# A change to a kernel

A Trainium2 kernel in raw Bass. Each change is traced through the code before it is run; then its result is given, and at the end why.

## The inputs

From the reference program:

~~~python
D_MODEL = 1024
BATCH = 1
SEQ = 256
DEPTH = 2
HEAD_DIM = 64
HGRN_WIDTH = D_MODEL // 4
HGRN_HEADS = HGRN_WIDTH // HEAD_DIM
HGRN_KEY_DIM = HEAD_DIM
HGRN_VAL_DIM = HEAD_DIM
HGRN_KEY_WIDTH = HGRN_HEADS * HGRN_KEY_DIM
HGRN_CHUNK = 64
ATTN_WIDTH = 3 * D_MODEL // 8
ATTN_HEADS = ATTN_WIDTH // HEAD_DIM
DILATED_PAIRS = ((128, 1), (512, 4), (2048, 16))
ATTN_BLOCK = 128
NUM_BUCKETS = 32
MAX_DISTANCE = 2048
SSM_WIDTH = D_MODEL - HGRN_WIDTH - ATTN_WIDTH
SSM_HEADS = SSM_WIDTH // HEAD_DIM
SSM_GROUPS = 2
SSM_STATE = 128
SSM_CONV = 4
SSM_CHUNK = 64
SSM_CONV_CH = SSM_WIDTH + 2 * SSM_GROUPS * SSM_STATE
MIX_WIDTH = HGRN_WIDTH + ATTN_WIDTH + SSM_WIDTH
IN_SIZES = (HGRN_KEY_WIDTH, HGRN_KEY_WIDTH, HGRN_WIDTH, HGRN_WIDTH, ATTN_WIDTH, ATTN_WIDTH, ATTN_WIDTH, SSM_WIDTH, SSM_CONV_CH, SSM_HEADS)
IN_COLS = 2 * HGRN_KEY_WIDTH + 2 * HGRN_WIDTH + 3 * ATTN_WIDTH + SSM_WIDTH + SSM_CONV_CH + SSM_HEADS
PEER_HEADS = 8
PEER_NKEYS = 128
PEER_DKEY = 128
def setup_inputs(seed=0):
    out = dict(first_inputs(seed))
    for name, value in second_inputs(seed + 1).items():
        if name != "x":
            out[name + "_2"] = value
    return out
def setup_inputs(seed=0):
    import zlib
    import numpy as np
    out = dict(_drawn_inputs(seed))
    spreads = {}
    factors = {'hgrn_norm_w': 6.446,
     'q_norm_w': 8.0,
     'k_norm_w': 8.0,
     'rel_bias': 3.554,
     'ssm_d': 5.503,
     'ssm_norm_w': 3.073,
     'ffn_norm_w': 8.0,
     'peer_w_query': 2.682,
     'peer_sub_keys': 2.692,
     'peer_down': 2.978,
     'peer_up': 2.681,
     'norm_mix_2': 4.598,
     'norm_ffn_2': 2.954,
     'norm_final_2': 8.21,
     'rg_conv_b_2': 3.059,
     'rg_b_a_2': 29.031,
     'rg_b_x_2': 22.028,
     'nsa_b_gate_2': 64.0,
     'nsa_pe_k_2': 64.0,
     'nsa_pe_v_2': 64.0}
    for name, (base, spread) in spreads.items():
        noise = np.random.default_rng([zlib.crc32(name.encode()), seed]).standard_normal(out[name].shape)
        drawn = base * np.exp(spread * noise) if base else spread * noise
        out[name] = jnp.asarray(drawn.astype(out[name].dtype))
    for name, factor in factors.items():
        out[name] = (out[name] * factor).astype(out[name].dtype)
    return out
~~~

## The kernel

This version passes the check below. Parts that the changes do not touch are left out, as marked.

~~~python
from contextlib import ExitStack
import numpy as np
import concourse.bass as bass
from concourse import mybir
F32 = mybir.dt.float32
U32 = mybir.dt.uint32
U8 = mybir.dt.uint8
ALU = mybir.AluOpType
ACT = mybir.ActivationFunctionType
AX = mybir.AxisListType
P = 128
T = 256
TT = T // P
D = 1024
KD = D // P
# ... lines 16 to 43 left out
HEAD_AT = tuple(4 * g + i for half in range(2) for i in range(4) for g in (2 * half, 2 * half + 1))
# ... lines 45 to 52 left out
TILES = TILES0 + TILES1 + TILES2
GBUF = 4
# ... lines 55 to 68 left out
LAST_PAIRS = GBUF
# ... lines 70 to 114 left out
def program(nc, I, out):
    ctx = ExitStack()
    with ctx:
        def sb(n, s, d=F32):
            return ctx.enter_context(nc.sbuf_tensor(n, s, d))
        ring = sb("weight_ring", [P, SLOTS * SLOT])
        X = sb("residual", [P, TT, D])
# ... lines 122 to 139 left out
        picked = sb("choice_by_pair", [P, 2, TILES])
# ... lines 141 to 156 left out
        at = Places()
# ... lines 158 to 161 left out
        MIX = at(TT, D)
# ... lines 163 to 197 left out
        XN = at4(TT, D)
        JUNK = at4(TT, D)
# ... lines 200 to 210 left out
        PAIR = at4(GBUF, 2 * D)
        ACC, GX = at4(3, D), at4(2, D)
# ... lines 213 to 216 left out
        at4 = Places(NKEYS * DT_TOK + 2 * 2 * D)
        QT = at4(PH, T)
        at5 = Places(2 * TT * D)
        YG, RG_Y, XR, RG_R, RG_I, RG_T, RG_V, RG_A = (at5(KD, T) for _ in range(8))
        rt = at5(8, 8)
        at6 = Places(2 * TT * D)
# ... lines 223 to 231 left out
        OA = at6(TT, D)
# ... lines 233 to 243 left out
        nrow = at6(48 + D)
# ... lines 245 to 249 left out
        at7 = Places(2 * TT * D)
# ... lines 251 to 264 left out
        SST = stat[:, 0:24]
# ... lines 266 to 315 left out
        pair_loaded = [ctx.enter_context(nc.semaphore(f"pair_loaded{i}")) for i in range(GBUF)]
# ... lines 317 to 322 left out
        def _(sp):
# ... lines 324 to 337 left out
            def mixer_loads():
                sp.dma_start(TOEP, bass.AP(tensor=toep_dram.tensor, offset=0, ap=[[1, P], [384, AH], [1, T]])).then_inc(
                    S["toeplitz_loaded"], 16)
                sp.dma_start(sel[0:SH, :, :], I["c_sel"]).then_inc(S["sel_loaded"], 16)
# ... lines 342 to 388 left out
            hybrid_block = [lambda b: I["dense_h"][0, b], lambda b: I["dense_h"][1, b]]
            x = I["x"].rearrange("b (t p) d -> p (b t) d", p=P)
            sp.dma_start(X[:, 0, :], x[:, 0, :]).then_inc(rows_loaded[0], 16)
            sp.dma_start(X[:, 1, :], x[:, 1, :]).then_inc(rows_loaded[1], 16)
            sp.dma_start(ident[:], I["c_ident"]).then_inc(first_loaded, 16)
            block(0, 0, hybrid_block[0])
            for dst, name in ((lball, "lower_bounds_in"), (arena[:, 30300:31324].rearrange("p (l t) -> p l t", t=P), "c_masks"),
                              (causal, "c_causal"), (anti, "c_anti"), (iota, "c_iota")):
                sp.dma_start(dst[:], I[name]).then_inc(const_loaded, 16)
            sp.dma_start(arena[0:NUM_BUCKETS + 1, 31600:31600 + AH], I["rel_bias_aug"]).then_inc(const_loaded, 16)
            sp.dma_start(arena[0:NUM_BUCKETS + 1, 31700:31700 + 384], I["c_bucket"]).then_inc(const_loaded, 16)
# ... lines 400 to 405 left out
            rg_block = lambda b: I["dense_rg"][b]
            nsa_block = lambda b: I["dense_nsa"][b]
            mixer_loads()
            dense(0, hybrid_block[0])
            peer(0, lambda i: I["experts"][0, i], hybrid_block[1])
# ... lines 411 to 414 left out
            peer(1, lambda i: I["experts"][1, i], rg_block)
            sp.wait_ge(S["back_turned"], TT)
            enter(2)
            for dst, name in ((ncol, "cols_nsa"), (nrow, "rows_nsa"), (ZC[:, :, 2, 0:32], "pe_nsa"), (W2, "w2_nsa"), (dcon, "c_distance"),
                              (valid, "c_valid")):
                src = I[name].partition_broadcast(P) if name == "rows_nsa" else I[name]
                sp.dma_start(dst, src).then_inc(S["nsa_loaded"], 16)
            dense(2, rg_block)
            stream(2, lambda i: I["mlp"][0, i], nsa_block)
            enter(3)
            dense(3, nsa_block)
            stream(3, lambda i: I["mlp"][1, i])
# ... lines 427 to 432 left out
        def _(pe):
# ... lines 434 to 529 left out
            def stream():
# ... lines 531 to 553 left out
                def products(p):
                    a = [act_c[:, (2 * p + j) % 4, tt * P:(tt + 1) * P] for tt in range(TT) for j in range(2)]
                    b = [mlp_buffer(2 * p + j)[:, D + c * 512:D + (c + 1) * 512] for j in range(2) for c in range(2)]
# ... lines 557 to 930 left out
            for r in range(32):
                for w in range(2):
                    for half in range(2):
                        p0 = 64 * half
                        last = mm(bank[2 * w + half][64 * w:64 * w + 64, 0:45].rearrange("p (c n) -> p c n", n=NC), w1[p0:p0 + 64, w, r, :],
# ... lines 936 to 941 left out
            def cmp_out():
                pe.wait_ge(S["cmp_act"], 4)
                for half in range(2):
                    mm(bank[4][64 * half:64 * half + 64, 0:30], W2[0:64], HID[0:64, half, :], start=True, stop=True)
# ... lines 946 to 949 left out
            def nsa_scores(n, br):
# ... lines 951 to 961 left out
                for tt in range(TT):
                    for half in range(2):
                        p0 = 64 * half
                        q = Q8[p0:p0 + 64, n, tt * P:(tt + 1) * P]
                        if br == 0:
                            o = bank[half][:, tt * P:tt * P + (tt + 1) * P]
                            kk = KS[p0:p0 + 64, n // 4, 0:(tt + 1) * P]
                        else:
                            o = bank[half][:, tt * (NC + P):NC + P + tt * (T + NC)]
# ... lines 971 to 1011 left out
                last.then_inc(S["nsa_turned"], 1)
            def nsa_values(h):
                g = HEAD_AT[h] // 4
                x = (g % 2) * 2 + g // 2
                pe.wait_ge(S["nsa_PT"], h + 1)
                if h >= 2:
                    pe.wait_ge(S["nsa_copied"], h - 1)
                o = bank[6 + h % 2][:, 0:390].rearrange("p (n d) -> p n d", n=6)
                for tt in range(TT):
                    for br in range(2):
                        for j in range(tt + 1):
                            mm(o[:, 2 * br + tt, :], PTN[:, h % 2, br * 512 + (tt + j) * P:br * 512 + (tt + j + 1) * P],
                               VS[:, br, j, g, :], start=j == 0, stop=j == tt)
                    last = mm(o[:, 4 + tt, :], PTN[0:NC, h % 2, tt * 512 + 384:tt * 512 + 512], VC[0:NC, x, :], start=True, stop=True)
                last.then_inc(S["nsa_product"], 1)
            for p in range(NH // 2):
                if p + 1 < NH // 2:
                    nsa_scores(p + 1, 0)
                if p == 0:
                    query_tile(0)
                nsa_turn(2 * p)
                if p:
                    nsa_values(2 * p - 1)
                if p + 1 < NH // 2:
                    nsa_scores(p + 1, 1)
                nsa_turn(2 * p + 1)
                if p:
                    heads_turn(p - 1)
                nsa_values(2 * p)
                if 0 < p < 4:
                    query_tile(p)
                if p >= 4:
                    early_out(p - 4)
            nsa_values(NH - 1)
            out_bank = lambda tt, c: bank[4 + 2 * ((7 + c) % 2) + tt][:]
            late = range(KD // 2, KD - 1)
            pe.wait_ge(S["nsa_copied"], NH - 1)
            pe.wait_ge(S["mix_T"], KD - 1)
            for c in range(2):
                out_part(0, c, late, out_bank(0, c), True, False)
            heads_turn(KD - 1)
            pe.wait_ge(S["nsa_copied"], NH)
            out_part(1, 0, late, out_bank(1, 0), True, False)
            pe.wait_ge(S["mix_T"], KD)
            for c in range(2):
                out_part(0, c, (KD - 1,), out_bank(0, c), False, True).then_inc(S["proj_done"], 1)
            out_part(1, 1, late, out_bank(1, 1), True, False)
            for c in range(2):
                out_part(1, c, (KD - 1,), out_bank(1, c), False, True).then_inc(S["proj_done"], 1)
            stream()
        @block.gpsimd
        def _(pool):
            for l in range(DEPTH):
                enter(l)
                pool.wait_ge(S["norm_hidden"], 8)
                for n, (t0, t1) in enumerate(((GT0, T), (GT1, GT0))):
                    tokens, times = t1 - t0, P // (t1 - t0)
                    nc.gpsimd.tensor_copy(REPEATED[:, n].rearrange("p k (r t) -> p k r t", t=tokens),
                                          HT[:, :, t0:t1].unsqueeze(2).broadcast_to([P, KD, times, tokens])).then_inc(
                                              S["rows_repeated"], 1)
                def move(batch):
                    half = TILES0 // 2
                    pool.wait_ge(S["pack_ready"], batch + 1)
                    for h in range(2):
                        c = batch * TILES0 + h * half
                        pool.dma_start(picked[64 * h:64 * h + 64, :, batch * half:(batch + 1) * half],
                                       pack[GT0 - P:P, :, c:c + half]).then_inc(pack_moved, 16)
                def gather(j):
                    if j == MOVE_AT:
                        move(1)
                        for h in range(4):
                            pool.dma_start(picked[32 * h:32 * h + 32, :, TILES0:TILES0 + TILES1],
                                           pack[GT1 - P:GT0 - P, :, h * TILES1:(h + 1) * TILES1]).then_inc(pack_moved, 16)
                    if MOVE_AT < j <= MOVE_AT + 16:
                        h = j - MOVE_AT - 1
                        pool.dma_start(picked[8 * h:8 * h + 8, :, TILES0 + TILES1:TILES],
                                       pack[GT2 - P:GT1 - P, :, h * TILES2:(h + 1) * TILES2]).then_inc(pack_moved, 16)
                    if j == TILES0 // 2:
                        pool.wait_ge(pack_moved, 16 * (24 * l + 24))
                    if j >= GBUF:
# ... lines 1092 to 1100 stand in the diff
                    nc.gpsimd.tensor_tensor(HACT[:, s, 0:g], LATE[:, s % 3, 0:g], HACT[:, s, 0:g], ALU.mult).then_inc(S["late_gated"], 1)
                move(0)
                pool.wait_ge(pack_moved, 16 * (24 * l + 2))
                j = GBUF + sum(ROUTE_TILES) + 3
                for n in range(j):
                    gather(n)
                for s in range(HALF, NKEYS):
                    if s > CUT[0]:
                        late(s)
                    if s in LATE_TILES:
                        gather(j)
                        j += 1
                for j in range(j, TILES):
                    gather(j)
            for section in range(DEPTH, DEPTH + 2):
                enter(section)
                x = [X[:, tt, c * 512:(c + 1) * 512] for tt in range(TT) for c in range(2)]
                pool.wait_ge(S["hidden_act"], STEPS_MLP + 1)
                nc.gpsimd.tensor_tensor(x[0], x[0], OUT1, ALU.add).then_inc(S["out_summed"], 1)
                pool.wait_ge(S["out_parts"], 1)
                nc.gpsimd.tensor_tensor(x[2], x[2], OUT2[:, 0, :], ALU.add).then_inc(S["out_summed"], 1)
                pool.wait_ge(S["out_parts"], 2)
                nc.gpsimd.tensor_tensor(x[3], x[3], OUT2[:, 1, :], ALU.add).then_inc(S["out_summed"], 1)
        @block.scalar
        def _(act):
            A = nc.scalar.activation
            def norm_tile(count, tt, added=None):
                for c in range(2):
                    if added is None:
                        act.wait_ge(rows_loaded[tt], 16)
                    else:
                        act.wait_ge(added, 2 * tt + c + 1)
                    A(JUNK[:, tt, c * 512:(c + 1) * 512], X[:, tt, c * 512:(c + 1) * 512], ACT.Square,
                      accum_out=SST[:, 16 + 2 * tt + c:17 + 2 * tt + c]).then_inc(S["norm_squares"], 1)
                act.wait_ge(S["norm_mean"], count * TT + tt + 1)
                A(SST[:, 4 + tt:5 + tt], SST[:, 2 + tt:3 + tt], ACT.Sqrt).then_inc(S["norm_root"], 1)
            def norm(count, added=None):
                for tt in range(TT):
                    norm_tile(count, tt, added)
            def root_ahead():
                A(stat[:, 254:255], stat[:, 253:254], ACT.Sqrt)
            def norm_added():
                act.wait_ge(S["out_added"], 1)
                act.sem_inc(S["proj_out_act"], 2)
                norm(1, S["out_added"])
            def out_half(b, dst, half=0, **kw):
                act.wait_ge(S["proj_done"], 2 * b + 1 + half)
                A(dst, bank[4 + 2 * (b % 2) + half][:, 0:dst.free_size()], ACT.Copy, **kw).then_inc(S["proj_out_act"], 1)
            act.dma_start(pcols[:], I["cols_h"].rearrange("l p c -> p l c")).then_inc(cols_loaded, 16)
            for l in range(DEPTH):
                act.dma_start(prows[:, l, :], I["rows_h"][l].partition_broadcast(P)).then_inc(params_loaded, 16)
            act.dma_start(pdts[:, :, 0:2], I["dts_h"].rearrange("l h c -> h l c")).then_inc(params_loaded, 16)
            act.dma_start(subks[:], I["subk_h"].rearrange("l p n -> p l n")).then_inc(params_loaded, 16)
            act.dma_start(rcol[:], I["cols_rg"]).then_inc(params_loaded, 16)
            act.wait_ge(one_ready, 1)
            root_ahead()
            def hybrid(l):
                pdt = pdts[:, l, :]
                if l == 0:
                    norm(0)
                    act.wait_ge(bounds_done, 2)
                    A(lball[:], lball[:], ACT.Exp).then_inc(bounds_exp, 1)
                out_half(0, QC, scale=HD ** -0.5)
                act.wait_ge(S["proj_done"], 2)
                A(GE, bank[5][:], ACT.Exp, scale=-1.0).then_inc(S["gate_exp"], 1)
                act.wait_ge(S["forget_ready"], 1)
                A(LC, LC, ACT.Ln).then_inc(S["log_forget"], 1)
                for lv in range(8):
                    act.wait_ge(S["level_exponent"], lv + 1)
                    A(EX[:, lv, :], EX[:, lv, :], ACT.Exp).then_inc(S["level_decay"], 1)
                out_half(1, XC[:, 0:2, :].rearrange("p a b -> p (a b)"))
                out_half(2, XC[:, 4:6, :].rearrange("p a b -> p (a b)"))
                act.wait_ge(params_loaded, 80)
                A(pdt[:, 2:3], pdt[:, 1:2], ACT.Exp).then_inc(S["a_exp"], 1)
                act.wait_ge(S["dt_bent"], 1)
                A(tmp2[0:SH, :], tmp1[0:SH, :], ACT.Exp).then_inc(S["dt_exp"], 1)
                out_half(3, U[:, 0, 0:512])
                act.wait_ge(S["conv_done"], 1)
                A(XA[:], XV[:], ACT.Silu).then_inc(S["xbc_act"], 1)
                act.wait_ge(S["proj_out_act"], 4)
# ... lines 1181 to 1251 left out
                def pair(j):
# ... lines 1253 to 1256 left out
                    A(cpair[:, u:u + 1], cpair[:, u:u + 1], ACT.Copy, scale=picked[:, 1, j:j + 1]).then_inc(S["pair_weight"], 1)
# ... lines 1258 to 1326 left out
            def gelu_half(b, tiles):
                for half in range(2):
                    act.wait_ge(S["proj_done"], 2 * b + 1 + half)
                    last = A(YG[:, tiles + 2 * half:tiles + 2 * half + 2, :].rearrange("p a b -> p (a b)"),
                             bank[4 + 2 * (b % 2) + half][:], ACT.Gelu_apprx_tanh)
# ... lines 1332 to 1362 left out
            for w in range(2):
                for half in range(2):
                    x = 2 * w + half
                    p0 = 64 * w
                    A(HID[p0:p0 + 64, half, :], bank[x][p0:p0 + 64, 0:30], ACT.Gelu_apprx_tanh, bias=CBIAS[p0:p0 + 64, x:x + 1]).then_inc(S["cmp_act"], 1)
# ... lines 1368 to 1409 left out
        def _(dve):
# ... lines 1411 to 1415 left out
            def norm_rows(count, tt, weights=None):
                half = SST[:, 16 + 2 * tt:18 + 2 * tt]
                dve.wait_ge(S["norm_squares"], 4 * count + 2 * tt + 1)
                link(V.tensor_scalar(SST[:, tt:tt + 1], half[:, 0:1], 1.0 / D, EPS, ALU.mult, ALU.add))
                dve.wait_ge(S["norm_squares"], 4 * count + 2 * tt + 2)
                V.scalar_tensor_tensor(SST[:, 2 + tt:3 + tt], half[:, 1:2], 1.0 / D, SST[:, tt:tt + 1], ALU.mult, ALU.add).then_inc(
# ... lines 1422 to 1470 left out
            def hybrid(l):
# ... lines 1472 to 1638 left out
                    add(V.tensor_scalar(DEC[:, h, 0:T], row, small[:, 16 + h:17 + h], 0.0, ALU.subtract, ALU.min))
                    V.tensor_scalar(DEC[:, h, T:384], row[:, P:T], small[:, 24 + h:25 + h], 0.0, ALU.subtract, ALU.min).then_inc(
                        S["decay_exponent"], 1)
                sync()
                add(V.tensor_tensor(YS[:].rearrange("p t (h v) -> p t h v", v=HD), XS[:],
                                    bc(prow[:, 576:582].unsqueeze(1).unsqueeze(3), [P, 2, SH, HD]), ALU.mult))
                for g in range(SG):
                    dve.wait_ge(S["decay_ready"], g + 1)
                    V.tensor_tensor(DEC[:, 3 * g:3 * g + 3, :], DEC[:, 3 * g:3 * g + 3, :], bc(GT[:, g, :].unsqueeze(1), [P, 3, 384]),
                                    ALU.mult).then_inc(S["decayed_scores"], 1)
                out_half(5, U[:, 1, 1024:1536])
                dve.wait_ge(S["proj_out_act"], 6)
                dve.wait_ge(S["proj_out_dve"], 6)
                qk_in = U[:, :, U_Q:U_Q + 768].rearrange("p t (h v) -> p t h v", v=HD)
                link(V.tensor_tensor(SQ[:], qk_in, qk_in, ALU.mult))
                link(V.tensor_reduce(stat[:, 56:80], SQ[:].rearrange("p a b c -> p (a b) c"), AX.X, ALU.add))
                V.tensor_scalar(stat[:, 0:24], stat[:, 56:80], 1.0 / HD, EPS, ALU.mult, ALU.add).then_inc(S["qk_mean"], 1)
                dve.wait_ge(S["qk_root"], 1)
                link(V.reciprocal(stat[:, 56:80], stat[:, 32:56]))
                rs = stat[:, 56:80].rearrange("p (a b) -> p a b", a=2)
                link(V.tensor_scalar(rs[:, :, 0:6], rs[:, :, 0:6], HD ** -0.5, None, ALU.mult))
                link(V.tensor_tensor(QK[:], qk_in, bc(rs.unsqueeze(3), [P, 2, 12, HD]), ALU.mult))
                for w in range(2):
                    add(V.tensor_tensor(QK[:, :, 6 * w:6 * w + 6, :], QK[:, :, 6 * w:6 * w + 6, :],
                                        bc(prow[:, 64 + 64 * w:128 + 64 * w].unsqueeze(1).unsqueeze(1), [P, 2, 6, HD]), ALU.mult))
                sync()
                dve.sem_inc(S["qk_normed"], 1)
                dve.wait_ge(S["ssm_product"], 1)
                for tt in range(TT):
                    V.tensor_tensor(YS[:, tt, :], bank[2 + tt][:, 0:384], YS[:, tt, :], ALU.add).then_inc(S["ssm_taken"], 1)
                dve.wait_ge(S["qk_turned"], 1)
                for tt in range(TT):
                    V.tensor_copy(QKT[:, 0:4, tt * P:(tt + 1) * P], bank[6 + tt][:].rearrange("p (j t) -> p j t", t=P)).then_inc(S["qk_T"], 1)
                    V.tensor_copy(QKT[:, 4:6, tt * P:(tt + 1) * P],
                                  bank[0][:, tt * T:(tt + 1) * T].rearrange("p (j t) -> p j t", t=P)).then_inc(S["qk_T"], 1)
                out_half(6, U[:, 1, 1536:2048])
                def negmax(h):
                    dve.wait_ge(S["att_scores"], h + 1)
                    add(V.reduce_max(stat[:, 2 * h:2 * h + 1], score_bank(h)[:, 0:P], AX.X))
                    add(V.reduce_max(stat[:, 2 * h + 1:2 * h + 2], score_bank(h)[:, P:384], AX.X))
                    sync()
                    V.tensor_scalar(stat[:, 80 + 2 * h:82 + 2 * h], stat[:, 2 * h:2 * h + 2], -1.0, None, ALU.mult).then_inc(
                        S["att_negmax"], 1)
                negmax(0)
                dve.wait_ge(S["ssm_taken"], 2)
                dve.wait_ge(S["z_silu"], 1)
                add(V.tensor_tensor(YS[:], YS[:], ZS, ALU.mult))
                negmax(1)
                add(V.tensor_tensor(YQ[:], YS[:], YS[:], ALU.mult))
                negmax(2)
                y4 = YS[:].rearrange("p t (g v) -> p (t g) v", g=SG)
                link(V.tensor_reduce(YST[:, 8:12], YQ[:].rearrange("p t (g v) -> p (t g) v", g=SG), AX.X, ALU.add))
                V.tensor_scalar(YST[:, 0:4], YST[:, 8:12], 1.0 / 192, EPS, ALU.mult, ALU.add).then_inc(S["ssm_mean"], 1)
                for h in range(3, AH - 1):
                    negmax(h)
                dve.wait_ge(S["ssm_root"], 1)
                link(V.reciprocal(YST[:, 8:12], YST[:, 4:8]))
                link(V.tensor_tensor(y4, y4, bc(YST[:, 8:12].unsqueeze(2), [P, 4, 192]), ALU.mult))
                V.tensor_tensor(MIX[:, :, 640:1024], YS[:], bc(prow[:, 192:576].unsqueeze(1), [P, 2, 384]), ALU.mult).then_inc(
                    S["mix_part"], 1)
                negmax(AH - 1)
                dve.wait_ge(S["mix_turned"], 1)
                V.tensor_copy(HT[:, 0:2, :], bank[4][:].rearrange("p (k t) -> p k t", k=2)).then_inc(S["mix_T"], 1)
                for tt in range(TT):
                    dve.wait_ge(S["mix_turned"], 2 + tt)
                    V.tensor_copy(HT[:, 5:8, tt * P:(tt + 1) * P], bank[5 + tt][:, 0:384].rearrange("p (k t) -> p k t", k=3)).then_inc(
                        S["mix_T"], 1)
                dve.wait_ge(S["att_probs"], 2 * AH)
                link(V.reciprocal(stat[:, 112:124], stat[:, 96:108]))
                dve.wait_ge(S["att_product"], 1)
                for tt in range(TT):
                    V.tensor_tensor(MIX[:, tt, 256:640].rearrange("p (h v) -> p h v", v=HD),
                                    bank[2 + tt][:, 0:384].rearrange("p (h v) -> p h v", v=HD),
                                    bc(stat[:, 112:124].rearrange("p (h t) -> p h t", t=2)[:, :, tt:tt + 1], [P, AH, HD]),
                                    ALU.mult).then_inc(S["mix_part"], 1)
                dve.wait_ge(S["mix_turned"], 4)
                V.tensor_copy(HT[:, 2:5, 0:P], bank[0][:, 0:384].rearrange("p (k t) -> p k t", k=3)).then_inc(S["mix_T"], 1)
                norm_added(7, pcol[:, 8:16])
                out_half(9, QT[:, 2:4, :].rearrange("p a b -> p (a b)"))
                i16 = I16[:].bitcast(U32)
# ... lines 1719 to 1725 stand in the diff
                    V.tensor_tensor_reduce(out=rows, in0=rows, in1=GX[:, group_of(j) % 2, :], scale=1.0, scalar=0.0, op0=ALU.mult, op1=ALU.add,
                                           accum_out=adot[:, j % 6:j % 6 + 1]).then_inc(S["pair_dot"], 1)
                def weigh(j):
                    dve.wait_ge(S["pair_weight"], j + 1)
                    rows, c = PAIR[:, j % GBUF, D:2 * D], cpair[:, j % 6:j % 6 + 1]
                    acc = ACC[:, group_of(j), :]
                    if j in (0, TILES0, TILES0 + TILES1):
                        V.tensor_scalar(acc, rows, c, None, ALU.mult).then_inc(S["pair_added"], 1)
                    else:
                        dve.wait_ge(S["pair_added"], j)
                        V.scalar_tensor_tensor(acc, rows, c, acc, ALU.mult, ALU.add).then_inc(S["pair_added"], 1)
                j = 0
                def tiles(count):
                    nonlocal j
                    for _ in range(count):
                        dot(j)
                        if j:
                            weigh(j - 1)
                        j += 1
                def key_top(a, lists, tile):
                    s1 = lambda b: SCORES[a, 4 * (b // 8)][:, b % 8, :]
                    for b in lists:
                        add(V.max(V16[:, a, b, 0:8], s1(b)))
                    sync()
                    for b in lists:
                        add(V.max_index(i16[:, a, b, 0:8], V16[:, a, b, 0:8], s1(b)))
                    sync()
                    for b in lists:
                        add(V.match_replace(s1(b), V16[:, a, b, 0:8], s1(b), -3.0e38))
                    sync()
                    tile()
                    for b in lists:
                        add(V.max(V16[:, a, b, 8:16], s1(b)))
                    sync()
                    tile()
                    for b in lists:
                        add(V.max_index(i16[:, a, b, 8:16], V16[:, a, b, 8:16], s1(b)))
                    sync()
                def choose(n, tile):
                    a, h0, h1 = ROUTES[n]
                    heads, lists, of = h1 - h0, slice(2 * h0, 2 * h1), (slice(None), a, slice(h0, h1))
                    add(V.tensor_copy(I16F[:, a, lists], i16[:, a, lists]))
                    v = V16[:, a, lists, :].rearrange("p (h c) k -> p h c k", c=2)
                    cand, wide = CAND[of], WIDE * TOPK
                    add(V.tensor_tensor(cand[:, :, 0:wide].rearrange("p h (i j) -> p h i j", j=TOPK),
                                        bc(v[:, :, 0, 0:WIDE].unsqueeze(3), [P, heads, WIDE, TOPK]),
                                        bc(v[:, :, 1, :].unsqueeze(2), [P, heads, WIDE, TOPK]), ALU.add))
                    add(V.tensor_tensor(cand[:, :, wide:CANDS].rearrange("p h (i j) -> p h i j", j=NARROW),
                                        bc(v[:, :, 0, WIDE:TOPK].unsqueeze(3), [P, heads, TOPK - WIDE, NARROW]),
                                        bc(v[:, :, 1, 0:NARROW].unsqueeze(2), [P, heads, TOPK - WIDE, NARROW]), ALU.add))
                    sync()
                    tile()
                    for b in range(heads):
                        add(V.max(TS[:, a, h0 + b, 0:8], cand[:, b, :]))
                    sync()
                    for b in range(heads):
                        add(V.max_index(pos[:, a, h0 + b, 0:8], TS[:, a, h0 + b, 0:8], cand[:, b, :]))
                    sync()
                    tile()
                    for b in range(heads):
                        add(V.match_replace(cand[:, b, :], TS[:, a, h0 + b, 0:8], cand[:, b, :], -3.0e38))
                    sync()
                    tile()
                    for b in range(heads):
                        add(V.max(TS[:, a, h0 + b, 8:16], cand[:, b, :]))
                    sync()
                    for b in range(heads):
                        add(V.max_index(pos[:, a, h0 + b, 8:16], TS[:, a, h0 + b, 8:16], cand[:, b, :]))
                    sync()
                    top, share = SST[:, 8 * a + h0:8 * a + h1], stat[:, 32 + 8 * a + h0:32 + 8 * a + h1]
                    link(V.tensor_copy(top, TS[:, a, h0:h1, 0:1].rearrange("p a b -> p (a b)")))
                    V.tensor_tensor(TS[of], TS[of], bc(top.unsqueeze(2), [P, heads, 16]), ALU.subtract).then_inc(S["gate_bent"], 1)
                    tile()
                    add(V.tensor_single_scalar(PA[of].bitcast(U32), pos[of], 4, ALU.logical_shift_right))
                    add(V.tensor_single_scalar(PB[of].bitcast(U32), pos[of], 15, ALU.bitwise_and))
                    sync()
                    add(V.tensor_copy(PAF[of], PA[of].bitcast(U32)))
                    add(V.tensor_copy(PBF[of], PB[of].bitcast(U32)))
                    sync()
                    add(V.tensor_scalar(PA[of].bitcast(U32), pos[of], 2, 3, ALU.logical_shift_right, ALU.bitwise_and))
                    add(V.tensor_scalar(PB[of], PAF[of], -float(WIDE), 0.0, ALU.add, ALU.max))
                    sync()
                    add(V.tensor_copy(N1[of], PA[of].bitcast(U32)))
# ... lines 1809 to 1829 left out
                def pack_half(n):
# ... lines 1831 to 1834 left out
                    link(V.tensor_scalar(pack[:, 0, c].bitcast(U32), pack[:, 1, c], pcol[:, COLS - 1:COLS], None, ALU.add))
# ... lines 1836 to 1904 left out
            def stream_dve():
                for p in range(MLP_PAIRS):
                    i, j = 2 * p, 2 * p + 1
                    b = [mlp_buffer(n)[:, D + c * 512:D + (c + 1) * 512] for n in (i, j) for c in range(2)]
# ... lines 1909 to 1969 left out
            for n in range(4):
                b, half = n // 2, n % 2
                dve.wait_ge(S["proj_done"], n + 1)
                xb = bank[4 + 2 * b + half][:].rearrange("p (c t) -> p c t", c=2)
# ... lines 1974 to 1984 left out
                if half:
# ... lines 1986 to 2102 left out
                    nsa_combine(h - 1)
                if p + 1 < NH // 2:
                    nsa_bend(h + 2, 1)
                    nsa_bend(h + 3, 1)
                    nsa_negmax(h + 2)
                nsa_combine(h)
                if p + 1 < NH // 2:
                    nsa_negmax(h + 3)
                if p >= 4:
                    tt, c = (p - 4) // 2, p % 2
                    dve.wait_ge(S["nsa_aside"], p + 1)
                    V.tensor_tensor(X[:, tt, c * 512:(c + 1) * 512], X[:, tt, c * 512:(c + 1) * 512], bank[2][:], ALU.add).then_inc(
                        S["nsa_part_added"], 1)
            nsa_combine(NH - 1)
            norm_added(7, ncol[:, 8:16])
            stream_dve()
            second_tile()
            for tt in range(TT):
                norm_rows(2, tt, nrow[:, 48:48 + D])
def t5_bucket(dist):
    exact = NUM_BUCKETS // 2
    d = np.maximum(dist, 1).astype(np.float32)
    large = exact + (np.log(d / exact) / np.log(MAX_DISTANCE / exact) * (NUM_BUCKETS - exact)).astype(np.int32)
    return np.where(dist < exact, dist, np.minimum(large, NUM_BUCKETS - 1)).astype(np.int32)
def constants():
    c = {}
    c["c_ident"] = np.eye(P, dtype=np.float32)
    c["c_anti"] = np.ascontiguousarray(np.eye(P, dtype=np.float32)[::-1])
    c["c_iota"] = np.tile(np.arange(P, dtype=np.float32), (P, 1))
    s, t = np.arange(P)[:, None], np.arange(P)[None, :]
    c["c_causal"] = (t >= s).astype(np.float32)
    masks = np.zeros((P, 8, P), np.float32)
    masks[:, 0] = s == t
    for lv in range(1, 8):
        b = 1 << (lv - 1)
        masks[:, lv] = (s // (2 * b) == t // (2 * b)) & ((s // b) % 2 == 0) & ((t // b) % 2 == 1)
    c["c_masks"] = masks
    sel = np.zeros((SH, SH, P), np.float32)
    for h in range(SH):
        sel[h, h] = 1.0
    c["c_sel"] = sel
    dist = T - 1 - np.arange(384)
    ok = np.maximum(dist, 0)
    times = sum(((ok % dil == 0) & (ok <= 128 * dil)).astype(int) for dil in (1, 4, 16))
    times = np.where(dist >= 0, times, 0)
    onehot = np.zeros((NUM_BUCKETS + 1, 384), np.float32)
    seen = times > 0
    onehot[t5_bucket(ok)[seen], np.arange(384)[seen]] = 1.0
    onehot[NUM_BUCKETS] = np.where(seen, np.log(np.maximum(times, 1)), NEG).astype(np.float32)
    c["c_bucket"] = onehot
    i = np.arange(P)[:, None]
    key, late, end = i - np.arange(P), P + i - np.arange(T), np.arange(NC) * 16 + 31
    d = np.concatenate([key, late, i - end, key, late, P + i - end], 1)
    c["c_distance"] = np.where(d >= 0, d, -NEG).astype(np.float32)
    c["c_valid"] = np.stack([np.arange(P) >= 31, np.ones(P, bool)], 1).astype(np.float32)
    return c
def blocks_of(w, n=512):
    rows, cols = w.shape
    pad = -cols % n
    if pad:
        w = np.concatenate([w, np.zeros((rows, pad), w.dtype)], 1)
    v = w.reshape(KD, P, (cols + pad) // n, n).transpose(2, 1, 0, 3)
    return v.reshape(-1, P, KD * n)
def by_column(v):
    return v.reshape(-1, P).T
def layouts(a):
    m = dict(constants())
    m["x"] = a["x"]
    m["rel_bias_aug"] = np.concatenate([a["rel_bias"], np.ones((1, AH), np.float32)])
    m["lower_bounds_in"] = a["hgrn_lower_bounds"].reshape(DEPTH, 2, P).transpose(2, 0, 1)
    m["dense_h"] = np.stack([np.concatenate([blocks_of(a["w_in"][l])[list(IN_ORDER)], blocks_of(a["w_out"][l]), blocks_of(a["peer_w_query"][l])])
                             for l in range(DEPTH)])
    m["cols_h"] = np.stack([np.concatenate([
        by_column(a["attn_norm_w"][l]), by_column(a["ffn_norm_w"][l]),
        a["ssm_conv_w"][l].reshape(4, 7, P).transpose(2, 1, 0).reshape(P, 28), by_column(a["ssm_conv_b"][l]),
        np.full((P, 1), l * NKEYS * NKEYS, np.float32)], 1) for l in range(DEPTH)])
    m["rows_h"] = np.concatenate([a["hgrn_norm_w"], a["q_norm_w"], a["k_norm_w"], a["ssm_norm_w"], a["ssm_d"]], 1)
    m["dts_h"] = np.stack([a["ssm_dt_bias"], a["ssm_a_log"]], 2)
    m["subk_h"] = a["peer_sub_keys"].transpose(0, 1, 3, 2).reshape(DEPTH, P, NKEYS)
    down = a["peer_down"].reshape(DEPTH, NKEYS, NKEYS, KD, P).transpose(0, 2, 4, 3, 1).reshape(DEPTH, NKEYS, P, D)
    up = a["peer_up"].reshape(DEPTH, NKEYS, NKEYS, D).transpose(0, 2, 1, 3)
    pairs = lambda v: v.reshape(DEPTH, NKEYS // 2, 2, P, D).transpose(0, 1, 3, 2, 4).reshape(DEPTH, NKEYS // 2, P, 2 * D)
    m["experts"] = np.concatenate([pairs(down), pairs(up)], 1)
    m["expert_rows"] = np.concatenate([a["peer_down"].reshape(-1, D), a["peer_up"].reshape(-1, D)], 1)
    gates = np.concatenate([a["rg_w_a_2"][0], a["rg_w_x_2"][0]], 2).reshape(D, 512)
    rg_in = blocks_of(a["rg_w_in_2"][0])
    m["dense_rg"] = np.concatenate([rg_in[2:4], rg_in[0:1], blocks_of(gates), rg_in[1:2], blocks_of(a["rg_w_out_2"][0])])
    m["cols_rg"] = np.concatenate([
        by_column(a["norm_mix_2"][0]), by_column(a["norm_ffn_2"][0]),
        a["rg_conv_w_2"][0].reshape(4, KD, P).transpose(2, 1, 0).reshape(P, 32), by_column(a["rg_conv_b_2"][0]),
        by_column(a["rg_b_a_2"][0]), by_column(a["rg_b_x_2"][0]), by_column(a["rg_lambda_2"][0])], 1)
    w1 = np.stack([a["nsa_w1_k_2"][0], a["nsa_w1_v_2"][0]]).reshape(2, 32, HD, HD).transpose(2, 0, 1, 3).reshape(HD, -1)
    heads = (np.array(HEAD_AT)[:, None] * HD + np.arange(HD)).reshape(-1)
    nsa_in = np.concatenate([a["nsa_w_in_2"][0][:, heads], a["nsa_w_in_2"][0][:, NH * HD:]], 1)
    nsa_in = blocks_of(nsa_in)
    m["dense_nsa"] = np.concatenate([nsa_in[2:], np.concatenate([w1, w1])[None], nsa_in[:2], blocks_of(a["nsa_w_out_2"][0][heads])])
    m["cols_nsa"] = np.concatenate([by_column(a["norm_mix_2"][1]), by_column(a["norm_ffn_2"][1])], 1)
    m["rows_nsa"] = np.concatenate([a["nsa_b_gate_2"][0], a["norm_final_2"]])
    pe = np.stack([a["nsa_pe_k_2"][0], a["nsa_pe_v_2"][0]]).transpose(2, 0, 1)
    m["pe_nsa"] = np.concatenate([pe, pe])
    m["w2_nsa"] = np.concatenate([a["nsa_w2_k_2"][0], a["nsa_w2_v_2"][0]])
    f = a["mlp_w_up_2"].shape[2] // P
    up = a["mlp_w_up_2"].reshape(2, KD, P, f, P).transpose(0, 3, 2, 1, 4).reshape(2, f, P, D)
    m["mlp"] = np.concatenate([up, a["mlp_w_down_2"].reshape(2, f, P, D)], 3)
    return {k: np.ascontiguousarray(v) for k, v in m.items()}
def kernel(**inputs):
    from concourse import bacc
    from concourse.bass_utils import run_bass_kernel_spmd
    arrays = layouts({k: np.asarray(v) for k, v in inputs.items()})
    nc = bacc.Bacc("TRN2", target_bir_lowering=False, num_devices=1)
    ins = {n: nc.dram_tensor("in_" + n, a.shape, mybir.dt.from_np(a.dtype), kind="ExternalInput").ap() for n, a in arrays.items()}
    y = nc.dram_tensor("y_out", (1, T, D), F32, kind="ExternalOutput").ap()
    program(nc, ins, {"y": y})
    r = run_bass_kernel_spmd(nc, [{"in_" + n: a for n, a in arrays.items()}], core_ids=[0])
    return r.results[0]["y_out"]
~~~

## The check

Each version is built for the chip and then run in the instruction-level simulator with its race detector on. The run must end, and the outputs must be finite and agree with the reference within bounds. A version can fail by a data race, a semaphore race, a deadlock, NaN or inf, wrong values, a read of memory that it has not written, or a refusal by the build. The simulator fills memory that was never written with NaN and refuses most reads of bytes that still belong to an earlier tile. The race detector takes semaphore waits and drains, with what follows from them, as order. Queue order serves between TensorE's matmuls and transposes, except in the row-tile case below; on another engine it does not order a compute instruction's write after an earlier compute instruction's read, whatever the distance. It also counts as data races, when nothing orders them, two engines on one PSUM bank and 32-partition quadrant, reads included; two matmuls from different row tiles of one tiling mode into one bank and quadrant; and two Pool instructions in which different Q7 cores both read or both write the same 16 partitions, the cores being counted from each operand's start partition. A wait on an engine's compute instruction covers its earlier compute instructions. Most reads of SBUF or PSUM bytes last written under another tensor's name are refused, padding included.

## Change 1, to the kernel above

~~~diff
--- before.py
+++ after.py
@@ -1092,9 +1092,10 @@
                         pool.wait_ge(S["pair_added"], j - GBUF + 1)
                     if paced_by(j) > 0:
                         pool.wait_ge(S["step_used"], paced_by(j))
-                    pool.indirect_dma_start(PAIR[:, j % GBUF, :], None, I["expert_rows"],
-                                            bass.IndirectOffsetOnAxis(ap=picked[:, 0, j:j + 1].bitcast(U32), axis=0)).then_inc(
-                                                pair_loaded[j % GBUF], 16)
+                    for half in range(2):
+                        pool.indirect_dma_start(PAIR[:, j % GBUF, half * D:(half + 1) * D], None, I["expert_rows"][:, half * D:(half + 1) * D],
+                                                bass.IndirectOffsetOnAxis(ap=picked[:, 0, j:j + 1].bitcast(U32), axis=0)).then_inc(
+                                                    pair_loaded[j % GBUF], 16)
                 def late(s):
                     g = gated_before(s)
                     pool.wait_ge(S["hidden_kept"], put_by(s))
@@ -1719,7 +1720,7 @@
                 pos = POS[:].bitcast(U32)
                 def dot(j):
                     n = len(range(j % GBUF, TILES, GBUF)) * l
-                    dve.wait_ge(pair_loaded[j % GBUF], 16 * (n + j // GBUF + 1))
+                    dve.wait_ge(pair_loaded[j % GBUF], 32 * (n + j // GBUF + 1))
                     if j == TILES0 + TILES1:
                         dve.wait_ge(S["pair_rows"], 11)
                     rows = PAIR[:, j % GBUF, 0:D]
~~~

### Trace

1. The diff, in order.
 - Hunk 1, Pool `gather(j)`: one indirect DMA of a 2048-column row into `PAIR[:, j % GBUF, :]` becomes two of 1024 columns each. Source and destination are both sliced `half * D:(half + 1) * D`. Each adds 16 to `pair_loaded[j % GBUF]`.
 - Hunk 2, Vector `dot(j)`: the wait multiplier on `pair_loaded[j % GBUF]` goes from 16 to 32.
 - No buffer, bank or shape is added.

2. Destination coverage. `PAIR = at4(GBUF, 2 * D)` with `GBUF = 4` and `D = 1024`. Half 0 fills columns 0:1024 and half 1 fills 1024:2048 of one slot. The two writes are disjoint and their union is the old write. Each partition row is 4096 bytes, so offsets stay on element boundaries and inside the tensor.

3. Source contents. `m["expert_rows"]` concatenates `peer_down.reshape(-1, D)` and `peer_up.reshape(-1, D)` along axis 1, so a row has 2048 float32. Half 0 is the down row and half 1 the up row. `dot` uses `PAIR[:, j % GBUF, 0:D]` against `GX`, and `weigh` uses `D:2 * D`. If the row address is index times 2048 plus the slice offset, both readers get the old data.

4. Does the indirect form accept a source whose column slice starts at element 1024 while its row stride stays 2048? The axis is 0, the AP of the slice keeps stride 2048, and half 1 carries offset 1024. A builder that scaled the index by the sliced width would fetch wrong rows, and one that demanded offset zero would refuse half 1. The Trainium skill does not say which applies. The printed lines do not settle this; it stays an open risk for H or F.

5. Semaphore values, layer 0. `dot(0)`: n = 0, waits 32 * 1 = 32; slot 0 has received 16 + 16 from j = 0. `dot(4)`: waits 64, after j = 0 and j = 4 gave 64. At a middle trip, j = 41: slot 1, 41 // 4 + 1 = 11 visits, wait 352 = 11 * 32. The last j of a slot gives visits `len(range(j % GBUF, TILES, GBUF))`, which is exactly n for l = 1, so the first wait there is 32 * (n + 1). The counts match throughout.

6. Can a wait be met by the wrong increments? The Trainium skill's DMA page warns that two DMAs in flight on one semaphore can satisfy a partial wait. Here both halves of j share a semaphore, yet 32 more is reachable only when both have posted all 16. Could j + 4 help fill it? `gather(j)` for `j >= GBUF` waits `S["pair_added"]` at `j - GBUF + 1`, so j = 4 needs `weigh(0)` finished, and `weigh(0)` sits behind `dot(0)` on the Vector queue. No foreign increment exists while the wait is pending.

7. Reuse of the slot. Both halves of gather 4 are issued after the same Pool wait on `pair_added >= 1`. `weigh(0)` is the last reader of columns 1024:2048. It waits `pair_weight >= 1`, and the weight is made by ACT's `pair(j)`, whose opening lines are left out. The in-place write of columns 0:1024 by `dot(0)` is earlier on Vector than `weigh(0)`, and a wait on an engine's compute instruction covers its earlier compute instructions. Neither write after read nor write after write is left bare.

8. Does `weigh` still see landed data? It reads the half delivered by the second DMA. The Vector wait in `dot(j)` at 32 covers both halves, and `weigh(j)` follows it on that engine. Layer 1's first four gathers have no `pair_added` wait and rely on Pool's earlier waits, such as `pool.wait_ge(S["norm_hidden"], 8)`; the split changes neither their position nor their predecessors.

9. Other consumers of `pair_loaded`. Printed lines show only `dot`. A wait elsewhere with the old factor would lie in lines left out, so nothing can be claimed about it.

10. Index operand and queue. `picked[:, 0, j:j + 1]` is read twice, both times after the same `pack_moved` waits; reads do not conflict. The later rewriting of `picked` in layer 1 is separated by the same dots, which now imply both reads are over. Each DMA has 128 rows of 4 KiB, far above the 512-byte minimum. Descriptors double, with at most four tiles outstanding. Deadlock is not created, because Pool waits before both halves and never between them.

11. Weighing. Counts, coverage and slot reuse hold by the printed lines. The riskiest new access is the half 1 gather with its offset source; its completion is closed by `dve.wait_ge(pair_loaded[j % GBUF], 32 * (...))`, but acceptance of the slice by the builder is not shown. A refusal would be the first failure and wrong rows the next candidate. The forecast is a pass, with modest confidence.

Verdict before the run: it passes the check (chance of passing: 54 in 100).

### Result

The version was refused by the build.

~~~text
AssertionError: indirect_dma_start: the indexed AP [[2048, 32768], [1, 1024]] (in_ when in_offset is given, out when out_offset is given) must be contiguous. The chip reads each indexed row at base + index * (product of the sizes after the offset axis) and ignores the AP's strides. Index a contiguous view instead, for example flatten the tensor and multiply the indices by the real row stride.
  line 2216, in kernel: program(nc, ins, {"y": y})
  line 1062, in program: @block.gpsimd
  line 1107, in _: gather(n)
  line 1096, in gather: pool.indirect_dma_start(PAIR[:, j % GBUF, half * D:(half + 1) * D], None, I["expert_rows"][:, half * D:(half + 1) * D],
~~~

## Trying a fix

The build refuses the indexed source in `gather`: the AP `[[2048, 32768], [1, 1024]]` has 32768 rows at stride 2048, of which 1024 elements are named. Step 4 left this open. The change's slice `I["expert_rows"][:, half * D:(half + 1) * D]` makes it, because `m["expert_rows"]` joins `peer_down` and `peer_up` along axis 1. The message says that the chip ignores the strides and goes to base + index * 1024, so index 1 would start in the second half of row 0. The assertion does not name the offset. One repair is to give each half a contiguous source whose row is 1024 wide. A flattened view would need the indices doubled, and a second index column for the odd rows. Two tables made in `layouts` leave the indices in `picked` right as they are.

~~~diff
--- before.py
+++ after.py
@@ -1094,5 +1094,5 @@
                         pool.wait_ge(S["step_used"], paced_by(j))
                     for half in range(2):
-                        pool.indirect_dma_start(PAIR[:, j % GBUF, half * D:(half + 1) * D], None, I["expert_rows"][:, half * D:(half + 1) * D],
+                        pool.indirect_dma_start(PAIR[:, j % GBUF, half * D:(half + 1) * D], None, I[("expert_down", "expert_up")[half]],
                                                 bass.IndirectOffsetOnAxis(ap=picked[:, 0, j:j + 1].bitcast(U32), axis=0)).then_inc(
                                                     pair_loaded[j % GBUF], 16)
@@ -2185,5 +2185,6 @@
     pairs = lambda v: v.reshape(DEPTH, NKEYS // 2, 2, P, D).transpose(0, 1, 3, 2, 4).reshape(DEPTH, NKEYS // 2, P, 2 * D)
     m["experts"] = np.concatenate([pairs(down), pairs(up)], 1)
-    m["expert_rows"] = np.concatenate([a["peer_down"].reshape(-1, D), a["peer_up"].reshape(-1, D)], 1)
+    m["expert_down"] = a["peer_down"].reshape(-1, D)
+    m["expert_up"] = a["peer_up"].reshape(-1, D)
     gates = np.concatenate([a["rg_w_a_2"][0], a["rg_w_x_2"][0]], 2).reshape(D, 512)
     rg_in = blocks_of(a["rg_w_in_2"][0])
~~~

Each table is a contiguous [32768, 1024] input, so index * 1024 reaches the row meant and no slice or offset remains. The layer offset is already in the index, and the table bytes total the same. Both halves still add 16 each toward the wait at 32 per visit. The remaining risks are a left-out use of `expert_rows`, or a left-out wait on `pair_loaded` with the old factor. Neither seems likely, so a pass is expected. Chance of passing: 88 in 100.

The patched version passed the check.

The run confirms that two contiguous 1024-wide tables are accepted and give right values; it was not run on a chip. The patch cures the fault: both gathers and the wait at 32 stay, no order is added, and only the joined table is given up. "index 1 would start in the second half of row 0" is true of half 0; from half 1's base it would be the start of row 1. The second index column that the try asks of a flattened view is needed where both halves index from the table's start.

## Why change 1 failed

The deciding rule comes from the message: the row size that the chip multiplies by is taken from the indexed AP itself, so a column slice changes the address of every row but the first, whichever columns it names. Before the change these lines were safe because `gather` indexed the whole `I["expert_rows"]`, where row size and row stride were equal. Both halves have the same pattern, so half 0 likely met the assertion first.

On a chip. The build refuses this version, so no program exists and nothing reaches a chip.

The trace in hindsight. Step 4 found the right place: "A builder that scaled the index by the sliced width would fetch wrong rows, and one that demanded offset zero would refuse half 1." It then left the question open, and step 11 forecast a pass over it. The refusal does not concern a nonzero offset: half 0, at offset zero, breaks the rule as well. The stride and the narrower row could be worked out from the concatenation and the slice; with the indexed-row rule known, they settle the case. Step 3 made the opposite condition, "If the row address is index times 2048 plus the slice offset", the basis of its conclusion. Step 11 names half 1 as the riskiest access; both halves were.

The semaphore counts of step 5 (32 per use, 352 at j = 41) recount correctly, and the patched version keeps them. Step 10's "at most four tiles outstanding" agrees with `GBUF = 4`.

To carry over. When an indirect DMA's indexed side becomes a column slice, compare the row stride with the product of the sizes after the offset axis. If they differ, as 2048 and 1024 do here, the builder refuses it even at offset zero.
